# A change to a kernel

A Trainium2 kernel in Tile. Each change is traced through the code before it is run; then its result is given, and at the end why.

## The inputs

From the reference program:

~~~python
D_MODEL = 2048
BATCH = 1
SEQ = 256
DEPTH = 1
EPS = 1e-6
ROPE_THETA = 500000.0
HEAD_DIM = 128
ROPE_DIM = HEAD_DIM // 4
GDN_HEADS = 8
GDN_DK = HEAD_DIM
GDN_DV = HEAD_DIM
GDN_CONV = 4
GDN_CHUNK = 64
NSA_HEADS = 16
NSA_GROUPS = 2
NSA_HPG = NSA_HEADS // NSA_GROUPS
NSA_DK = HEAD_DIM
CMP_LEN = 32
CMP_STRIDE = 16
CMP_HIDDEN = 256
SLC_LEN = 64
SLC_TOPK = 16
WIN = 512
NSA_QBLOCK = 64
PEER_HEADS = 8
PEER_NKEYS = 128
PEER_EXPERTS = PEER_NKEYS * PEER_NKEYS
PEER_QDIM = 256
PEER_TOPK = 16
PEER_TOKBLOCK = 128
GDN_QK_W = GDN_HEADS * GDN_DK
GDN_V_W = GDN_HEADS * GDN_DV
NSA_Q_W = NSA_HEADS * NSA_DK
NSA_KV_W = NSA_GROUPS * NSA_DK
IN_WIDTHS = (GDN_QK_W, GDN_QK_W, GDN_V_W, GDN_V_W, GDN_HEADS, GDN_HEADS,
             NSA_Q_W, NSA_KV_W, NSA_KV_W, NSA_KV_W, NSA_KV_W, NSA_KV_W, NSA_KV_W, 3 * NSA_HEADS,
             D_MODEL, D_MODEL)
D_IN = 2 * GDN_QK_W + 2 * GDN_V_W + 2 * GDN_HEADS + NSA_Q_W + 6 * NSA_KV_W + 3 * NSA_HEADS + 2 * D_MODEL
NEG = -1e30
~~~

The reference program's inputs, by name, type and shape:

~~~text
x: float32 [1, 256, 2048]
c: float32 [1, 2048]
positions: int32 [1, 256]
ada_w: float32 [1, 2048, 12288]
ada_b: float32 [1, 12288]
norm1_w: float32 [1, 2048]
norm2_w: float32 [1, 2048]
w_in: float32 [1, 2048, 11840]
gdn_conv_w: float32 [1, 4, 3072]
gdn_A_log: float32 [1, 8]
gdn_dt_bias: float32 [1, 8]
gdn_norm_w: float32 [1, 128]
cmp_pos_k: float32 [1, 32, 128]
cmp_w1_k: float32 [1, 4096, 256]
cmp_w2_k: float32 [1, 256, 128]
cmp_pos_v: float32 [1, 32, 128]
cmp_w1_v: float32 [1, 4096, 256]
cmp_w2_v: float32 [1, 256, 128]
w_branch_gdn: float32 [1, 1024, 2048]
w_branch_nsa: float32 [1, 2048, 2048]
w_out: float32 [1, 2048, 2048]
peer_wq: float32 [1, 2048, 2048]
peer_keys1: float32 [1, 8, 128, 128]
peer_keys2: float32 [1, 8, 128, 128]
peer_u: float32 [1, 16384, 2048]
peer_v: float32 [1, 16384, 2048]
final_norm_w: float32 [2048]
~~~

## The kernel

This version passes the check below. Parts that the changes do not touch are left out, as marked.

~~~python
from contextlib import ExitStack
import numpy as np
import concourse.bass as bass
from concourse import mybir
F32 = mybir.dt.float32
F32R = mybir.dt.float32r
BF = mybir.dt.bfloat16
I32 = mybir.dt.int32
U32 = mybir.dt.uint32
AF = mybir.ActivationFunctionType
OP = mybir.AluOpType
AX = mybir.AxisListType
PSUM = bass.MemoryType.PSUM
DRAM = bass.MemoryType.DRAM
T = 256
D = 2048
KT = 16
# ... lines 18 to 31 left out
def _chunks():
    out = [("c0", _cols("a", 0, 8) + _cols("b", 0, 8) + _cols("g", 0, 48) + _cols("kc", 0, 256))]
    for h in range(NHG):
        out.append((f"h{h}", sum((_cols(n, 128 * h, 128) for n in "qkvz"), [])))
    out.append(("vcvs", _cols("vc", 0, 256) + _cols("vs", 0, 256)))
    out.append(("kskw", _cols("ks", 0, 256) + _cols("kw", 0, 256)))
    out.append(("vw", _cols("vw", 0, 256)))
    for j in range(4):
        out.append((f"nq{j}", _cols("nq", 512 * j, 512)))
    for j in range(4):
        out.append((f"ma{j}", _cols("ma", 512 * j, 512)))
        out.append((f"mb{j}", _cols("mb", 512 * j, 512)))
# ... lines 44 to 47 left out
for _n, _c in CHUNKS:
    WIN_AT[_n] = (_at, len(_c))
    _at += D * len(_c)
_CONSTS = {}
def _const_array():
    t = np.arange(128)
    ch = t // 64
    same = ch[:, None] == ch[None, :]
    parts = []
    def add(name, a):
        a = np.asarray(a, np.float32).reshape(128, -1)
        _CONSTS[name] = (sum(p.shape[1] for p in parts), a.shape[1])
        parts.append(a)
    add("ident", np.eye(128))
# ... lines 62 to 78 left out
    for tb in range(2):
# ... lines 80 to 83 left out
    inv = (np.float32(500000.0) ** (-np.arange(half, dtype=np.float32) / np.float32(half))).astype(np.float32)
    add("inv", np.repeat(inv[None, :], 128, 0))
    return np.concatenate(parts, 1)
CONSTS = _const_array()
def _ktiled(w, width):
    K, N = w.shape
    return w.reshape(K // 256, 2, 128, N // width, width).transpose(3, 0, 2, 1, 4).reshape(-1)
def layout(i):
    f = lambda a: np.ascontiguousarray(a)
# ... lines 93 to 99 stand in the diff
        [w[:, 2048 * part + 128 * k0:2048 * part + 128 * (k0 + n)].reshape(n * 2, 8 // n, 128, 128 * n)
         .transpose(0, 2, 1, 3).reshape(-1) for part in range(2) for k0, n in SLICES])
    d["ada_t"] = w[:, 2 * D:].reshape(4, 512, 64, 128).transpose(2, 0, 3, 1).reshape(-1)
    d["ada_b"] = f(i["ada_b"].reshape(6 * D))
    d["ada_bT"] = f(i["ada_b"].reshape(96, 128).T)
    d["n1T"] = f(i["norm1_w"].reshape(KT, 128).T)
    d["n2T"] = f(i["norm2_w"].reshape(KT, 128).T)
    w = i["w_in"][0]
    d["w_in"] = np.concatenate(
        [w[:, c].reshape(8, 2, 128, len(c)).transpose(0, 2, 1, 3).reshape(-1) for _, c in CHUNKS])
    d["convw"] = f(i["gdn_conv_w"].reshape(4, 3, 8, 128).transpose(3, 1, 2, 0).reshape(128, 96))
    d["alog"] = f(i["gdn_A_log"].reshape(8))
    d["dtb"] = f(i["gdn_dt_bias"].reshape(8))
    d["gnw"] = f(i["gdn_norm_w"].reshape(128))
    d["cposT"] = f(np.stack([i["cmp_pos_k"][0].T, i["cmp_pos_v"][0].T], 1).reshape(128, 64))
    d["cw1"] = f(np.stack([i[f"cmp_w1_{n}"][0].reshape(32, 128, 256) for n in "kv"])
                 .reshape(2, 8, 4, 128, 256).transpose(1, 0, 3, 2, 4).reshape(-1))
    d["cw2"] = f(np.stack([i[f"cmp_w2_{n}"][0].reshape(2, 128, 128) for n in "kv"])
                 .transpose(2, 0, 1, 3).reshape(128, 512))
# ... lines 119 to 123 left out
    d["wq"] = np.concatenate([_ktiled(w[:, :512], 512), w[:, 512:].reshape(2, 8, 128, 12, 128)
                              .transpose(3, 0, 2, 1, 4).reshape(-1)])
    d["keys"] = f(np.stack([i["peer_keys1"][0], i["peer_keys2"][0]]).transpose(3, 0, 1, 2).reshape(128, 2048))
    d["u"] = f(i["peer_u"][0].reshape(128, 128, 2, 8, 128).transpose(1, 2, 4, 3, 0).reshape(-1))
    d["v"] = f(i["peer_v"][0].reshape(128, 128, 2, 1024).transpose(2, 1, 0, 3).reshape(-1))
    d["fnw"] = f(i["final_norm_w"].reshape(D))
    return d
def flat(ap, off, *dims):
    return bass.AP(tensor=ap.tensor, offset=ap.offset + off, ap=[list(x) for x in dims])
# ... lines 133 to 135 left out
NMORE = 6
# ... lines 137 to 140 left out
NSPL = 5
NRAW = 4
# ... lines 143 to 147 left out
TKT = 2
# ... lines 149 to 154 left out
SLICES = [(0, 1), (1, 1)] + [(2 * i, 2) for i in range(1, 8)]
PART = "ma0 mb0 ma1 mb1 ma2".split()
# ... lines 157 to 161 left out
class Times:
    TABLES = {AF.Silu: 1, AF.Sigmoid: 2, AF.Exp: 3, AF.Sqrt: 4, AF.Ln: 5, AF.Sin: 6, AF.Gelu_apprx_tanh: 7}
    def __init__(self):
        self.free = dict.fromkeys([*"PVSGQD", "DQ"], 0.0)
        self.by, self.ready, self.used = {}, {}, {}
        self.slots, self.array = {}, []
        self.mark, self.table = 0.0, 0
    def tile(self, key, bufs, t):
        old = self.slots.setdefault(key, [])
        n = t.tensor.name
        self.ready[n] = self.used[n] = self.used.get(old[-bufs], 0.0) if len(old) >= bufs else 0.0
        old.append(n)
    def cost(self, e, op, out, ins, kw):
        n = out.free_size()
        if op == "dma_start":
            return 1.0 if e == "G" else 0.06
# ... lines 178 to 184 left out
        if e == "V":
# ... lines 186 to 188 left out
            return 0.066 + 0.06 * (op == "scalar_tensor_tensor") + n / (150 if op == "reciprocal" else 960)
        if e == "G":
            return 0.1 + n * (0.0016 if op == "scalar_tensor_tensor" else 0.0025)
        more = sum(isinstance(kw.get(k), bass.AP) for k in ("bias", "scale", "accum_out"))
        return (0.05 if self.psum(ins[0]) else 0.093) + 0.093 * more + n / 1200
    def beside(self, lhsT, out):
        r, c = lhsT.start_partition(), out.start_partition()
        new = r, r + lhsT.partition_size(), c, c + out.partition_size()
        if self.array and all(new[1] <= o[0] or o[1] <= new[0] or new[3] <= o[2] or o[3] <= new[2] for o in self.array):
            self.array.append(new)
# ... lines 199 to 203 left out
    def note(self, e, op, args, kw):
        aps = [a for a in list(args) + [v for k, v in kw.items() if k != "accum_out"] if isinstance(a, bass.AP)]
        outs, ins = aps[:1], aps[1:]
        if kw.get("accum_out") is not None:
            outs.append(kw["accum_out"])
# ... lines 209 to 223 left out
        if op == "dma_start":
            size = outs[0].nbytes() if callable(outs[0].nbytes) else outs[0].nbytes
            d = "DQ" if e == "Q" else "D"
# ... lines 227 to 246 left out
        self.pool, self.name, self.bufs, self.times = pool, name, bufs, times
    def tile(self, shape, dtype, name, tag=None, bufs=None):
        kw = {}
        if tag is not None:
            kw["tag"] = tag
        if bufs is not None:
            kw["bufs"] = bufs
        t = self.pool.tile(shape, dtype, name=name, **kw)
        self.times.tile((self.name, tag or name), bufs or self.bufs, t)
        return t
class Background:
    def __init__(self, times, cap, fill, pace):
        self.times, self.cap, self.queue, self.active = times, cap, [], []
# ... lines 260 to 262 left out
    def add(self, gen):
        self.queue.append(gen)
    def step(self):
        while len(self.active) < self.cap and self.queue:
            self.active.append([self.queue.pop(0), 0.0])
        for task in list(self.active):
# ... lines 269 to 271 left out
            try:
                v = next(task[0])
# ... lines 274 to 279 left out
    def until(self, test):
        n = 0
        while not test():
            n += 1
            assert n < 20000 and (self.queue or self.active)
# ... lines 285 to 288 left out
    def drain(self):
        self.until(lambda: not (self.queue or self.active))
class Tokens:
    def __init__(self, n):
        self.n = n
    def take(self, k=1):
        while self.n < k:
            yield
        self.n -= k
    def give(self, k=1):
        self.n += k
class Lanes:
    def __init__(self, n):
        self.free = list(range(n))
    def take(self):
        while not self.free:
            yield
        return self.free.pop(0)
    def give(self, i):
        self.free.append(i)
def build(nc, tc, A, out, dump=None, stop=None):
# ... lines 310 to 314 left out
    with ExitStack() as top:
        top.enter_context(tc.manual_schedule())
        try:
            _build(nc, tc, A, out, stacks, dump, at, stop)
# ... lines 319 to 322 left out
def _build(nc, tc, A, out, stacks, dump, at, stop_at):
    times = Times()
    V, S, G, PE, SP = (Timed(e, n, times) for e, n in (
        (nc.vector, "V"), (nc.scalar, "S"), (nc.gpsimd, "G"), (nc.tensor, "P"), (nc.sync, "Q")))
    def stack():
        stacks.append(ExitStack())
        return stacks[-1]
    def pool(st, name, bufs=1, space=None, side=None):
# ... lines 331 to 336 left out
    LEFT, RIGHT = "left", "right"
    top = stack()
    cst = pool(top, "cst", side=LEFT)
    pss = pool(top, "pss", 8, PSUM)
    dram = pool(top, "dram", 1, DRAM)
    def ps():
        return pss.tile([128, 512], F32, name="ps")
    def act(out, in_, func, bias=0.0, scale=1.0, **kw):
        return S.activation(out, in_, func, bias=bias, scale=scale, **kw)
    def acc2():
        bg.until(lambda: banks.n > 1)
        banks.n -= 2
        return [ps(), ps()]
    bg = Background(times, 9, lambda: "first" in done and next(ada_gen, None), lambda: PACE2 if "o7" in done else PACE)
    done = set()
    banks = Tokens(6)
    def wait_for(what):
        while what not in done:
# ... lines 355 to 357 left out
    class Stream:
        def __init__(self, jobs, nraw, nsplit, more=None, nmore=0, until=0):
            self.st = stack()
            self.raws = pool(self.st, "raws", nraw, side=LEFT)
            self.his = pool(self.st, "his", nsplit, side=LEFT)
            self.los = pool(self.st, "los", nsplit, side=LEFT)
            self.jobs, self.nraw, self.nsplit = jobs, nraw, nsplit
            self.pieces = [(i, hf) for i, j in enumerate(jobs) for hf in range(j[3] or 1)]
            self.raw, self.where, self.ready = [], [], []
            self.got = 0
            self.room, self.open_raw = [(self.raws, nraw), (more, nmore)], [0, 0]
            self.until = until
# ... lines 370 to 377 stand in the diff
                    break
                src, off, n, _, *stride = self.jobs[len(self.raw)]
                r = self.room[which[0]][0].tile([128, 1024], F32, name="raw", bufs=self.room[which[0]][1])
                SP.dma_start(r[:, :n], flat(src, off, (stride[0] if stride else n, 128), (1, n)))
                self.raw.append(r)
                self.where.append(which[0])
                self.open_raw[which[0]] += 1
        def advance(self, busy):
            self.load()
            while len(self.ready) < len(self.pieces):
                i, hf = self.pieces[len(self.ready)]
                if i >= len(self.raw):
                    break
                cuts = self.jobs[i][3]
                if not cuts:
                    self.ready.append((self.raw[i], None))
# ... lines 394 to 396 left out
                n = self.jobs[i][2] // cuts
                r = self.raw[i][:, hf * n:(hf + 1) * n]
                h = self.his.tile([128, 512], F32R, name="whi")
                l = self.los.tile([128, 512], F32R, name="wlo")
                S.copy(h[:, :n], r)
                V.tensor_tensor(l[:, :n], r, h[:, :n], OP.subtract)
                self.ready.append((h, l))
                self.open_cut += 1
                if hf == cuts - 1:
                    self.open_raw[self.where[i]] -= 1
                    self.load()
# ... lines 408 to 415 left out
            self.got += 1
            self.advance(0 if self.held else 1)
            return t
        def close(self):
            assert self.got == len(self.pieces)
            self.st.close()
    csp = {}
    c_all, c_com = CONSTS.shape[1], _CONSTS["ones"][0]
    cs = cst.tile([128, KT], F32, name="cs")
# ... lines 425 to 431 stand in the diff
    ident = C("ident")
    epst = cst.tile([128, 1], F32, name="epst")
    V.memset(epst, EPS)
    mcol = cst.tile([128, 6, KT], F32, name="mcol")
    modr = dram.tile([2, D], F32, name="modr")
    x1d = dram.tile([2, 128, D], F32, name="x1d")
    crowd = dram.tile([1, D], F32, name="crowd")
    gated = [dram.tile([128, 128, 128], F32, name=f"gated{tb}") for tb in range(2)]
    def zero_task():
        zero = per.tile([128, 512], F32, name="zero")
        V.memset(zero, 0.0)
        for js in range(0, 128, 4):
            for g in gated:
                S.dma_start(g[:, js:js + 4].rearrange("i j t -> i (j t)"), zero)
# ... lines 446 to 448 left out
    def jobs_win(n, kps=range(8)):
        off, w = WIN_AT[n]
        return jobs_w(A["w_in"], off, w, kps)
    def jobs_ks(n, ks):
        off, w = WIN_AT[n]
        return [(A["w_in"], off + ks[0] // 2 * 256 * w + ks[0] % 2 * w, len(ks) * w, len(ks), 2 * w)]
    def jobs_ada(sl):
        k0, n = SLICES[sl]
        return [(A["ada_w"], (part * 16 + k0) * D * 128 + i * 128 * 1024, 1024, 0)
                for part in (SH1, SC1) for i in range(2 * n)]
    SH1, SC1, G1, SH2, SC2, G2 = range(6)
    cmp_left = [(A["cw1"], i * 128 * 1024, 1024, 0) for i in range(16)]
    LEAVE = SLICES[-1][0] // 2
    jobs = jobs_ada(0)
    order = []
    for sl, (k0, nk) in enumerate(SLICES[:-1]):
        us = jobs_ada(sl + 1)
        nu = len(us)
        ks = range(k0, k0 + nk)
        mid = len(PART) // 2
        steps = ["c0", *PART[:mid], "h0", *PART[mid:]]
        until = len(steps) - 3
        for i, n in enumerate(steps):
            order.append((sl, n, ks))
            jobs += jobs_ks(n, ks)
            if i < until:
                for _ in range(nu // 2 if i % 2 else 0):
                    order.append("ada")
                    jobs.append(us.pop(0))
            else:
                order.append("ada")
    for n in ("c0", "h0"):
        for kp in range(LEAVE, 8):
            order.append((len(SLICES) - 1, n, (2 * kp, 2 * kp + 1)))
            jobs += jobs_win(n, (kp,))
    n_first = len(jobs)
    side = set()
    def jobs_mixed(n, js):
        for kp, j in enumerate(js):
            jobs.append(j)
            if n in CMP_AT and kp % CMP_EVERY == CMP_EVERY - 1 and cmp_left:
                side.add((n, kp + (LEAVE if n in PART else 0)))
                jobs.append(cmp_left.pop(0))
    CMP_EVERY = 4
    def jobs_of(n):
        if n[:2] == "wg":
            return jobs_w(A["wg"], int(n[2]) * 1024 * 512, 512, range(4))
        return jobs_win(n, range(LEAVE, 8) if n in PART else range(8))
# ... lines 497 to 501 left out
    for j in range(4):
        jobs += jobs_w(A["wn"], j * 2048 * 512, 512, range(8))
    for o, w in WO:
        jobs += jobs_w(A["wo"], o * 2048, w, range(8))
# ... lines 506 to 509 left out
    stream = Stream(jobs, NRAW, NSPL, pool(st_m, "more", side=RIGHT), NMORE, n_first)
    st_a = stack()
    sbp = pool(st_a, "adasb", side=LEFT)
    n2T = sbp.tile([128, KT], F32, name="n2T")
    crow = sbp.tile([128, D], F32, name="crow")
    st_f = stack()
    cfp = pool(st_f, "cfr", side=LEFT)
    cfr = cfp.tile([128, c_all - c_com], F32, name="cfr")
    n1T = cfp.tile([128, KT], F32, name="n1T")
    per = pool(st_f, "per", side=LEFT)
    act(cs, cs, AF.Silu)
    def lhs(tiles):
        return lambda k, tb: tiles[k // 4][:, k % 4, tb * 128:(tb + 1) * 128]
    def dense(accs, lhi, llo, w, ks, first, last, name=None, ready=None):
        for k in ks:
            if ready:
                need(ready(k))
            h, l = stream.get()
            hs, ls = h[:, :w], l[:, :w]
            for tb in range(2):
                a = accs[tb][:, :w]
# ... lines 531 to 534 left out
            if k % 2 and (name, k // 2) in side:
                next(cmp_gen)
# ... lines 537 to 546 left out
    def ada_sum(p, n):
        sb = sbp.tile([128, 512], F32, name="adas", bufs=2)
        S.copy(sb[:, :128 * n], p[:, :128 * n])
        return sb
    def ada_cols(sb, at, k0, n):
        pc = ps()
        for db in range(n):
            PE.matmul(pc[:, db:db + 1], sb[:, db * 128:(db + 1) * 128], C("sel"), start=True, stop=True)
        ks = slice(k0, k0 + n)
# ... lines 556 to 558 left out
    def rsqrt(out, in_, scale=1.0):
        act(out, in_, AF.Sqrt, bias=epst, scale=scale)
        V.reciprocal(out, out)
    def ada_late(parts, crow, acol, row, room):
        raws = []
        n = 64 * len(parts)
        def load():
            m = len(raws)
            r = room(m)
            SP.dma_start(r, flat(A["ada_t"], (64 * (parts[m // 64] - 2) + m % 64) * 128 * 512, (512, 128), (1, 512)))
            raws.append(r)
        for _ in range(2):
            load()
        yield
        for i, part in enumerate(parts):
            for m in range(64):
                r = raws[64 * i + m]
                q = m % 4
                V.scalar_tensor_tensor(r, r, 1.0, crow(q), op0=OP.mult, op1=OP.mult,
                                       accum_out=acol[:, m // 4, q:q + 1])
                if len(raws) < n:
                    load()
                yield
            col = mcol[:, part, :]
            V.tensor_reduce(col, acol, axis=AX.X, op=OP.add)
            V.tensor_tensor(col, col, adabT[:, 16 * part:16 * part + 16], OP.add)
            if part == SC2:
                V.scalar_tensor_tensor(col, col, 1.0, n2T, op0=OP.add, op1=OP.mult)
            if part in (G1, G2):
                yield bg.now() + 4.0
                p = ps()
                PE.transpose(p[:16, 0:128], col, ident)
                S.copy(row, p[:16, 0:128])
# ... lines 592 to 599 stand in the diff
            return all(part in done for part in parts)
        while not test():
            next(ada_gen, None)
            bg.step()
            times.free["P"] += 0.5
    st_x = stack()
    px = pool(st_x, "px", side=RIGHT)
# ... lines 607 to 622 stand in the diff
        x_t = x_ts[tb]
        ss = px.tile([128, 2], F32, name="ss", bufs=2)
        a, b = x_t[:, :D // 2], x_t[:, D // 2:]
        act(sq[0], a, AF.Square, accum_out=ss[:, 0:1])
        V.scalar_tensor_tensor(sq[1], b, 1.0, b, op0=OP.mult, op1=OP.mult, accum_out=ss[:, 1:2])
        V.tensor_reduce(rn[:, tb:tb + 1], ss, axis=AX.X, op=OP.add)
        rsqrt(rn[:, tb:tb + 1], rn[:, tb:tb + 1], 1.0 / D)
        p = ps()
        PE.matmul(p[:, 0:128], rn[:, tb:tb + 1].to_broadcast([128, 128]), ident, start=True, stop=True)
        S.copy(rnb[:, tb, :], p[:, 0:128])
    def x_turn(tb, k4):
        p = ps()
        for k in range(4):
            PE.transpose(p[:, k * 128:(k + 1) * 128], x_ts[tb][:, (4 * k4 + k) * 128:(4 * k4 + k + 1) * 128], ident)
        return p
    def x_out(tb, k4, p):
        V.tensor_tensor(xnT[:, 4 * k4:4 * k4 + 4, tb * 128:(tb + 1) * 128], p.rearrange("p (k t) -> p k t", k=4),
                        rnb[:, tb, None, :].to_broadcast([128, 4, 128]), OP.mult)
    hhi, hlo = [], []
    c0, h0 = acc2(), acc2()
    def h_slice(k0, n):
        for k in range(k0, k0 + n):
            if k % 4 == 0:
                hhi.append(hp.tile([128, 4, T], F32R, name="ht"))
                hlo.append(hp.tile([128, 4, T], F32R, name="ht"))
            hi, lo = hhi[-1][:, k % 4, :], hlo[-1][:, k % 4, :]
            h32 = px.tile([128, T], F32, name="h32", bufs=2)
            act(hi, xnT[:, k, :], AF.Identity, bias=mcol[:, SH1, k:k + 1], scale=mcol[:, SC1, k:k + 1])
            V.tensor_scalar(h32, xnT[:, k, :], mcol[:, SC1, k:k + 1], mcol[:, SH1, k:k + 1], op0=OP.mult, op1=OP.add)
            V.tensor_tensor(lo, h32, hi, OP.subtract)
            stream.hold = False
            if k > k0:
                stream.advance(0)
    def ada_front(sl):
        k0, n = SLICES[sl]
        sb = None
        for part in (SH1, SC1):
            p = ps()
            for i in range(2 * n):
                ada_tile(p, i, n, stream.get()[0])
                if part == SC1 and i == 2 * n - 1:
                    ada_cols(sb, SH1, k0, n)
                yield
# ... lines 666 to 687 stand in the diff
    for step in order:
        if step == "ada":
            next(u_gen, None)
            continue
# ... lines 692 to 697 stand in the diff
            for tb in range(2):
                if sl == 0:
                    (S.copy if tb else V.tensor_copy)(pt[n][:, tb, :], a[tb])
                else:
                    V.tensor_tensor(pt[n][:, tb, :], pt[n][:, tb, :], a[tb], OP.add)
            banks.give(2)
            if sl == len(SLICES) - 2:
                G.dma_start(partd[PART.index(n)], pt[n])
        else:
            dense(c0 if n == "c0" else h0, lhs(hhi), lhs(hlo), WIN_AT[n][1], ks, 0, 15)
# ... lines 708 to 714 stand in the diff
        return dense_all(n, lhs(hhi), lhs(hlo), KT, WIN_AT[n][1])
    st_o = stack()
    oaT = pool(st_o, "oaT", side=RIGHT)
    oah = oaT.tile([128, NHG, T], F32R, name="oah")
    oal = oaT.tile([128, NHG, T], F32R, name="oal")
    rp = pool(st_f, "rp", side=LEFT)
    st_g = stack()
    pg = pool(st_g, "pg", side=RIGHT)
    sig = per.tile([128, 2, 64], F32, name="sig")
# ... lines 724 to 739 left out
    halves = (slice(0, 64), slice(64, 128))
    def pre_task():
        ab = E[:, 0]
        for tb in range(2):
            V.tensor_copy(ab[:, tb, :], c0[tb][:, :64])
# ... lines 745 to 749 left out
        G.dma_start(posi, A["pos"])
        G.dma_start(dtb, flat(A["dtb"], 0, (0, 128), (1, 8)))
        G.dma_start(alog, flat(A["alog"], 0, (0, 128), (1, 8)))
        G.dma_start(gnw, flat(A["gnw"], 0, (1, 128), (1, 1)))
        G.dma_start(convw, A["convw"].rearrange("p (a b c) -> p a b c", a=3, b=8))
        for y in Yd:
            G.memset(y, 0.0)
        act(sig, ab, AF.Sigmoid)
        V.tensor_copy(gates, sig[:, :, 16:64].rearrange("p b (h c) -> p b h c", c=3))
        for tb in range(2):
# ... lines 760 to 765 left out
        for tb in range(2):
# ... lines 767 to 770 left out
        V.tensor_scalar(rn, rn, 12582912.0, None, op0=OP.add)
        V.tensor_scalar(rn, rn, 12582912.0, None, op0=OP.subtract)
# ... lines 773 to 792 left out
        act(e, e, AF.Exp, scale=-1.0)
        V.tensor_scalar(u1, e, 1.0, None, op0=OP.add)
        act(lnu, u1, AF.Ln)
        yield
        V.tensor_scalar(cc, u1, 1.0, None, op0=OP.subtract)
        V.tensor_tensor(cc, e, cc, OP.subtract)
        V.reciprocal(u1, u1)
        V.tensor_tensor(cc, cc, u1, OP.mult)
        V.tensor_tensor(lnu, lnu, cc, OP.add)
        V.tensor_scalar(xa, xa, 0.0, None, op0=OP.max)
# ... lines 803 to 805 left out
        p = ps()
        for tb in range(2):
# ... lines 808 to 821 left out
        for h0 in (0, 4):
            yield from banks.take()
            p = ps()
# ... lines 825 to 831 left out
            for h in range(h0, h0 + 4):
                for tb in range(2):
                    act(E[:, h, tb], pe[:, h - h0, tb], AF.Abs, bias=nGc[:, tb, h:h + 1])
            banks.give()
            act(E[:, h0:h0 + 4], E[:, h0:h0 + 4], AF.Exp, scale=-1.0)
        done.add("pre")
    def rope(dst, src, tb, n):
        t1 = rp.tile([128, n, 32], F32, name="rt1", bufs=2)
        b = lambda a, s: a[:, tb, None, s].to_broadcast([128, n, 16])
        lo, hi = slice(0, 16), slice(16, 32)
# ... lines 842 to 845 left out
    def transpose_to(p, src, n):
        for i in range(n):
            PE.transpose(p[:, i * 128:(i + 1) * 128], src[:, i, :], ident)
        return p[:, :n * 128].rearrange("p (n t) -> p n t", n=n)
    def kv_rot(a, o, dst, free):
        rts = []
        for tb in range(2):
            r = rp.tile([128, 2, 128], F32, name="kv_t", bufs=3)
            S.copy(r, a[tb][:, o:o + 256].rearrange("p (g d) -> p g d", g=2))
            rts.append(r)
# ... lines 856 to 858 left out
        for tb in range(2):
# ... lines 860 to 862 left out
        p = ps()
        for tb in range(2):
# ... lines 865 to 877 left out
    def gdn_head(h, a):
# ... lines 879 to 882 left out
        for tb in range(2):
            (V.tensor_copy if tb else S.copy)(qkv[:, tb, :], a[tb][:, :384])
            act(nz[:, tb, :], a[tb][:, 384:512], AF.Silu)
# ... lines 886 to 892 left out
        for i in range(3):
            p = ps()
            for tb in range(2):
                PE.transpose(p[:, tb * 128:(tb + 1) * 128], qkv[:, tb, i * 128:(i + 1) * 128], ident)
            act(cv[:, i, :], p[:, :T], AF.Copy, scale=convw[:, i, h, 3:4])
# ... lines 898 to 904 left out
        act(cv, cv, AF.Silu)
        yield
        yield from banks.take()
        pA = ps()
        pqk = pA.rearrange("p (b w d) -> p b w d", b=2, w=2)
        for tb in range(2):
            for w in range(2):
                PE.transpose(pqk[:, tb, w], cv[:, w, tb * 128:(tb + 1) * 128], ident)
# ... lines 913 to 917 left out
        act(sc[:, 0:2, :], sc[:, 0:2, :], AF.Sqrt, bias=epst)
        yield
        V.reciprocal(sc[:, 0:2, :], sc[:, 0:2, :])
# ... lines 921 to 926 left out
        p = ps()
        pv = p[:, 0:256].rearrange("p (b d) -> p b d", b=2)
        for tb in range(2):
            PE.transpose(pv[:, tb], cv[:, 2, tb * 128:(tb + 1) * 128], ident)
# ... lines 931 to 933 left out
        for tb in range(2):
            act(kb[:, tb, :], pqk[:, tb, 1], AF.Copy, scale=sc[:, 5, tb:tb + 1])
            for hf in range(2 - tb):
                act(kd[:, 2 * tb + hf, :], pqk[:, tb, 1], AF.Copy, scale=ekn[:, tb, hf, h:h + 1])
            act(vb[:, tb, :], pv[:, tb], AF.Copy, scale=sc[:, 3, tb:tb + 1])
# ... lines 939 to 947 left out
        if len(left) == PAIR:
            while left:
                left = [s for s in left if next(s, s) is not s]
# ... lines 951 to 961 left out
        G.memset(o1[0:64, 0, :], 0.0)
        po = ps()
        pov = po[:, 0:256].rearrange("p (b d) -> p b d", b=2)
        for n in range(4):
            tb, hf = n // 2, n % 2
            r = slice(64 * hf, 64 * hf + 64)
            if n:
                p = ps()
# ... lines 970 to 972 left out
                act(o1[r, tb, :], p[r, 128:256], AF.Copy, scale=gam[r, tb, h:h + 1])
                yield
            if n < 3:
                p = ps()
# ... lines 977 to 992 left out
        for tb in range(2):
            act(o2[:, tb, :], o1[:, tb, :], AF.Square, scale=sc[:, 0, tb:tb + 1], accum_out=so[:, tb:tb + 1])
        act(so[:, 2:4], so[:, 0:2], AF.Sqrt, bias=epst, scale=1.0 / 128)
        yield
        V.reciprocal(so[:, 2:4], so[:, 2:4])
        V.tensor_tensor(so[:, 2:4], so[:, 2:4], sc[:, 0, :], OP.mult)
        for tb in range(2):
# ... lines 1000 to 1004 left out
        p = ps()
        pv = transpose_to(p, o2, 2).rearrange("p b t -> p (b t)")
        act(oah[:, h, :], pv, AF.Copy, scale=gnw)
# ... lines 1008 to 1010 left out
    def solve(h, lane, cv, sc, kb, vb, QKm):
        p2 = ps()
        pqk = p2[:, 0:256].rearrange("p (b a t) -> p b a t", b=2, a=2)
        for tb in range(2):
            for r in halves:
                ts_ = slice(tb * 128 + r.start, tb * 128 + r.stop)
                PE.matmul(pqk[r, tb], cv[:, 1, ts_], cv[:, 0:2, ts_], start=True, stop=True)
        L = pg.tile([128, 2, 64], F32, name=f"L{lane}")
        for tb in range(2):
            V.scalar_tensor_tensor(L[:, tb, :], pqk[:, tb, 1], sc[:, 4, tb:tb + 1], E[:, h, tb, :],
                                   op0=OP.mult, op1=OP.mult)
        for tb in range(2):
# ... lines 1023 to 1037 left out
        for tb in range(2):
# ... lines 1039 to 1066 left out
        for tb in range(2):
# ... lines 1068 to 1083 left out
        for tb in range(2):
# ... lines 1085 to 1091 left out
        for tb in range(2):
# ... lines 1093 to 1105 left out
        for tb in range(2):
# ... lines 1107 to 1116 left out
        at = mixd[2 * int(n[2]) + (n[1] == "b")]
# ... lines 1118 to 1128 left out
        for tb in range(2):
# ... lines 1130 to 1159 left out
    def cmp_task():
# ... lines 1161 to 1164 left out
        for i in range(16):
            lq, w = i // 2, i % 2
            r, _ = stream.get()
# ... lines 1168 to 1226 left out
    for tb in range(2):
# ... lines 1228 to 1230 left out
        for tb in range(2):
# ... lines 1232 to 1237 left out
        for tb in range(2):
# ... lines 1239 to 1241 left out
        for tb in range(2):
# ... lines 1243 to 1249 left out
    pts, tk_h, tk_t = Lanes(3), Tokens(4), Tokens(TKT)
# ... lines 1251 to 1263 left out
        PE.matmul(a0, identb, mb, start=False, stop=True)
        cc = pA[:, 256:288].rearrange("p (b n) -> p b n", b=2)[:, :, 0:15]
        for tb in range(2):
# ... lines 1267 to 1282 left out
        for tb in range(2):
# ... lines 1284 to 1292 left out
        for tb in range(2):
# ... lines 1294 to 1309 left out
        for tb in range(2):
# ... lines 1311 to 1348 left out
        for tb in range(2):
# ... lines 1350 to 1366 left out
        for tb in range(2):
# ... lines 1368 to 1393 left out
    def x1_norm(tb):
# ... lines 1395 to 1397 left out
        V.tensor_scalar(dg[:, tb, :], ident, r, None, op0=OP.mult)
    def xr_load(j):
        o, w = WO[j]
        xr = xp.tile([128, 2, 512], F32, name="xr", bufs=2)
        G.dma_start(xr[:, :, :w], A["x"][:, :, o:o + w].rearrange("b p d -> p b d"))
        return xr
    xrs = [xr_load(0)]
    for j, (o, w) in enumerate(WO):
        c = slice(o, o + w)
        xr = xrs[j]
        if j + 1 < len(WO):
            xrs.append(xr_load(j + 1))
# ... lines 1410 to 1413 left out
        else:
            act(r1, ss1[:, :, 0], AF.Sqrt)
            po = acc2()
            dense(po, oT(yh), oT(yl), w, range(16 - NLAST), 0, 15)
            last = [stream.get() for _ in range(NLAST)]
# ... lines 1419 to 1430 left out
    stream.close()
    dump("x1", x1)
    at("x1")
    jobs2 = jobs_w(A["wq"], 0, 512, range(8))
    for ct in range(4, 16):
        jobs2 += [(A["wq"], (2 * ct + i) * 128 * 1024, 1024, 2) for i in range(2)]
    for j in range(128):
        jobs2 += [(A["u"], (2 * j + i) * 128 * 1024, 1024, 2) for i in range(2)]
    for j in range(256):
        jobs2 += [(A["v"], j * 128 * 1024, 1024, 2)]
    stream = Stream(jobs2, 4, 4)
    h2 = [hp.tile([128, 2, 2, T], F32R, name="ht") for _ in range(8)]
    def h2_of(k):
        return h2[k // 2][:, k % 2, 0], h2[k // 2][:, k % 2, 1], h2[k // 2][:, k % 2].rearrange("p n t -> p (n t)")
    def h2_pairs(k2s):
        new = [ps() for _ in k2s]
        for tb in range(2):
# ... lines 1448 to 1454 left out
    q4 = [ps() for _ in range(4)]
    for k in range(17):
        if k == 0:
            stream.advance(0)
        if k < 16:
            pk = pairs[k // 2][:, k % 2 * 256:k % 2 * 256 + 256]
            hi, lo, _ = h2_of(k)
            h32 = xp.tile([128, T], F32, name="h32b", bufs=2)
            act(hi, pk, AF.Identity, bias=mcol[:, 3, k:k + 1], scale=mcol[:, 4, k:k + 1])
# ... lines 1464 to 1467 left out
        if k:
            h, l = stream.get()
            hi, lo, _ = h2_of(k - 1)
# ... lines 1471 to 1477 left out
    pA_ = pool(st_A, "A", 1, side=RIGHT)
    sp = pool(st_A, "sp", side=RIGHT)
    gates_of = []
    def gates_load(j):
        g = sp.tile([128, 2, 2, 128], F32, name="gates2", bufs=NGT)
        for tb in range(2):
            G.dma_start(g[:, tb], gated[tb][:, j:j + 2])
        gates_of.append(g)
# ... lines 1486 to 1488 left out
    act_by = [pA_.tile([128, n, T], F32, name=f"A{i}") for i, n in enumerate((JA, 128 - JA))]
# ... lines 1490 to 1500 left out
    G.dma_start(keys.rearrange("p w h k -> p (w h k)"), A["keys"])
# ... lines 1502 to 1504 left out
    work = [[tmp(512) for _ in range(4)]]
# ... lines 1506 to 1517 left out
    def top16(val, idx, src, copy):
        V.max(out=val[:, 0:8], in_=src)
        V.max_index(out=idx[:, 0:8], in_max=val[:, 0:8], in_values=src)
        V.match_replace(out=copy, in_to_replace=val[:, 0:8], in_values=src, imm_value=MIN)
        V.max(out=val[:, 8:16], in_=copy)
        V.max_index(out=idx[:, 8:16], in_max=val[:, 8:16], in_values=copy)
    def route_task():
        for h in range(8):
# ... lines 1526 to 1529 left out
            p = ps()
# ... lines 1531 to 1535 left out
            S.copy(s, p)
            yield bg.now() + RPACE
            for tb in range(2):
                for w in range(2):
                    o = slice((2 * tb + w) * 128, (2 * tb + w) * 128 + 128)
                    top16(vv[:, tb, w, h, :], ii[:, tb, w, h, :], s[:, o], s2[:, o])
                    yield bg.now() + RPACE
                c = slice(tb * 256, tb * 256 + 256)
# ... lines 1544 to 1548 left out
            if h % NSET == NSET - 1:
                yield from settle(slice(h - NSET + 1, h + 1))
                done.add(f"settled{h}")
        done.add("gate")
    def settle(hs_):
# ... lines 1554 to 1559 left out
        for tb in range(2):
# ... lines 1561 to 1568 left out
        for tb in range(2):
# ... lines 1570 to 1574 left out
        ns = slice(16 * hs_.start, 16 * hs_.stop)
        sm = vv[:, 0, 0, hs_, 0:2].rearrange("p h b -> p b h")
        V.tensor_reduce(sm, gw[:, :, hs_], axis=AX.X, op=OP.add)
        V.reciprocal(sm, sm)
# ... lines 1579 to 1581 left out
        V.scalar_tensor_tensor(i, i, 128.0, j, op0=OP.mult, op1=OP.add)
# ... lines 1583 to 1591 left out
    def stat512(p, h, l, k0, n):
        for k in range(n):
            kk = k0 + k
            w, wl_ = h[:, k * 128:(k + 1) * 128], l[:, k * 128:(k + 1) * 128]
            a, _, ab = h2_of(kk)
# ... lines 1597 to 1599 left out
    def stat256(p, h, l, k0, n):
        for k in range(n):
            kk = k0 + k
            w, wl_ = h[:, k * 128:(k + 1) * 128], l[:, k * 128:(k + 1) * 128]
            a, b, _ = h2_of(kk)
# ... lines 1605 to 1609 left out
    for ct in range(16):
        if ct < 4:
            S.copy(qhs[ct], q4[ct][:, :T])
        else:
            p = ps()
            for i in range(4):
                h, l = stream.get()
                stat256(p[:, :T], h, l, 4 * i, 4)
            S.copy(qhs[ct], p[:, :T])
# ... lines 1619 to 1621 left out
    for j in range(128):
        if j == JA:
            need("gate")
        p = ps()
        wide = "gate" in done
        for i in range(4):
            h, l = stream.get()
# ... lines 1629 to 1635 left out
        if wide:
            t = ep.tile([128, T], F32, name="aj", bufs=2)
            S.copy(t, p[:, T:])
# ... lines 1639 to 1650 left out
    rf = sp.tile([128, 2], F32, name="rf")
    g2b, fwb, x1l = [], [], [None, None]
    def last_load(dst, src):
        G.dma_start(dst, src)
        return dst
    def x1_load(half):
        x1l[half] = [last_load(vp_(), x1d[tb, :, 1024 * half:1024 * half + 1024]) for tb in range(2)]
    def g2_task():
        crow = [last_load(vp_(), flat(crowd, 1024 * i, (0, 128), (1, 1024))) for i in range(2)]
# ... lines 1660 to 1662 left out
        for m, v in enumerate(ada_late((G2,), lambda q: crow[q // 2][:, q % 2 * 512:q % 2 * 512 + 512],
# ... lines 1664 to 1666 left out
        for half in range(2):
            g2b.append(last_load(vp_(), flat(modr, D + 1024 * half, (0, 128), (1, 1024))))
        x1_load(1)
        for half in range(2):
            fwb.append(last_load(vp_(), flat(A["fnw"], 1024 * half, (0, 128), (1, 1024))))
# ... lines 1672 to 1678 left out
    def w_split(j):
# ... lines 1680 to 1682 left out
        S.copy(wh, a)
        V.tensor_tensor(wl_, a, wh, OP.subtract)
        return wh, wl_
    def x2_square(half, tb, c, acc):
        act(acc, x1l[half][tb][:, 512 * c:512 * c + 512], AF.Square, accum_out=ssf[:, tb, 2 * half + c:2 * half + c + 1])
    def x2(half, tb, c, acc, between=lambda: None):
        cs_ = slice(512 * c, 512 * c + 512)
        x = x1l[half][tb][:, cs_]
        V.tensor_tensor(acc, acc, g2b[half][:, cs_], OP.mult)
        between()
        V.tensor_tensor(x, x, acc, OP.add)
    def x2_task(accs):
        yield bg.now() + 4.0
        act(rf, ssf[:, :, 0], AF.Sqrt)
        yield bg.now() + 4.0
        for tb in range(2):
            for c in range(2):
                x2(0, tb, c, accs[tb][c])
                yield
                x2_square(0, tb, c, accs[tb][c])
                yield bg.now() + 2.0
        for tb in range(2):
            V.tensor_tensor(x1l[0][tb], x1l[0][tb], fwb[0], OP.mult)
            yield bg.now() + 3.0
# ... lines 1707 to 1724 stand in the diff
        PE.matmul(acc, w[0][:, c], piece[1], start=False, stop=False)
        PE.matmul(acc, w[1][:, c], piece[0], start=False, stop=last)
        bg.step()
    V.memset(ssf, 0.0)
    gate_mult(0)
    gate_mult(2)
    ws = [w_split(j) for j in range(AHEAD)]
    for half in range(2):
        accs = [[ps() for c in range(2)] for tb in range(2)]
        for j in range(126 if half else 128):
            w = ws.pop(0)
            if j + AHEAD < 128 or half == 0:
                ws.append(w_split((j + AHEAD) % 128))
            if half == 0 and j % 2 and j + 3 < 128:
                gate_mult(j + 3)
            for n in range(2):
                piece = stream.get()
                for tb in range(2):
                    products(accs[tb][n], w, tb, piece, j == 0, j == 127)
        need("last")
        if half == 0:
            bg.add(x2_task(accs))
    bg.drain()
    pieces = [stream.get() for _ in range(4)]
    for tb in range(2):
        for n in range(2):
# ... lines 1751 to 1767 stand in the diff
    import concourse.tile as tile
    from concourse.bass_utils import run_bass_kernel_spmd
    arrays = layout({n: np.asarray(a) for n, a in inputs.items()})
    nc = bacc.Bacc("TRN2", target_bir_lowering=False, num_devices=1)
    A = {n: nc.dram_tensor(n, a.shape, mybir.dt.from_np(a.dtype), kind="ExternalInput").ap() for n, a in arrays.items()}
    out = nc.dram_tensor("out", (2, 128, D), F32, kind="ExternalOutput").ap()
    with tile.TileContext(nc) as tc:
        build(nc, tc, A, out)
    r = run_bass_kernel_spmd(nc, [arrays], core_ids=[0])
    return r.results[0]["out"].reshape(1, T, D)
~~~

## The check

Each version is built for the chip and then run in the instruction-level simulator with its race detector on. The run must end, and the outputs must be finite and agree with the reference within bounds. A version can fail by a data race, a semaphore race, a deadlock, NaN or inf, wrong values, a read of memory that it has not written, or a refusal by the build. The simulator fills memory that was never written with NaN and refuses most reads of bytes that still belong to an earlier tile. Tile gives a tile its slot at its first write; tiles of one tag take their slots in the order in which the code first writes them, while other ready work may be reordered; a deadlock over slots is found when the kernel is built.

## Change 1, to the kernel above

~~~diff
--- before.py
+++ after.py
@@ -93,7 +93,6 @@
     d = {"consts": CONSTS}
     d["x"] = f(i["x"].reshape(2, 128, D))
     d["cT"] = f(i["c"].reshape(KT, 128).T)
-    d["c"] = f(i["c"].reshape(D))
     d["pos"] = f(i["positions"].reshape(2, 128).T)
     w = i["ada_w"][0]
     d["ada_w"] = np.concatenate(
@@ -370,8 +369,8 @@
             self.open_cut = 0
             self.held = False
             self.hold = False
-        def load(self):
-            while len(self.raw) < len(self.jobs):
+        def load(self, upto=None):
+            while len(self.raw) < (upto or len(self.jobs)):
                 early = len(self.raw) < self.until
                 which = [i for i in ((1, 0) if early else (0,)) if self.open_raw[i] < self.room[i][1]]
                 if not which:
@@ -425,7 +424,7 @@
     SP.dma_start(cs, A["cT"])
     adabT = cst.tile([128, 96], F32, name="adabT")
     ccom = cst.tile([128, c_com], F32, name="ccom")
-    SP.dma_start(ccom, A["consts"][:, :c_com])
+    S.dma_start(ccom, A["consts"][:, :c_com])
     def C(name):
         o, w = _CONSTS[name]
         return ccom[:, o:o + w] if o < c_com else cfr[:, o - c_com:o - c_com + w]
@@ -592,8 +591,9 @@
                 G.dma_start(flat(modr, D if part == G2 else 0, (128, 16), (1, 128)), row)
             done.add(part)
             yield
+    adarow = sbp.tile([16, 128], F32, name="adarow")
     ada_gen = ada_late((G1, SH2, SC2), lambda q: crow[:, 512 * q:512 * q + 512], sbp.tile([128, 16, 4], F32, name="acol"),
-                       sbp.tile([16, 128], F32, name="adarow"),
+                       adarow,
                        lambda m: sbp.tile([128, 512], F32, name="adas", bufs=2))
     def ada_until(*parts):
         def test():
@@ -607,16 +607,17 @@
     csb = px.tile([128, KT, 32], F32, name="csb")
     xnT = px.tile([128, KT, T], F32, name="xnT")
     x_ts = []
+    stream.load(4 * SLICES[0][1])
+    sq = px.tile([128, 2, D // 2], F32, name="big", bufs=5)
+    sq = [sq[:, 0], sq[:, 1]]
     for tb in range(2):
-        x_t = px.tile([128, D], F32, name="big", bufs=4)
+        x_t = px.tile([128, D], F32, name="big", bufs=5)
         SP.dma_start(x_t, A["x"][tb])
         x_ts.append(x_t)
     G.dma_start(adabT, A["ada_bT"])
     G.dma_start(n1T, A["n1T"])
     G.dma_start(n2T, A["n2T"])
-    G.dma_start(crow, flat(A["c"], 0, (0, 128), (1, D)))
     V.tensor_copy(csb, cs[:, :, None].to_broadcast([128, KT, 32]))
-    sq = [px.tile([128, D // 2], F32, name=f"sq{i}") for i in range(2)]
     rn = px.tile([128, 2], F32, name="rn")
     rnb = px.tile([128, 2, 128], F32, name="rnb")
     def x_norm(tb):
@@ -666,22 +667,29 @@
             sb = ada_sum(p, n)
         ada_cols(sb, SC1, k0, n)
         yield
+        if sl == 0:
+            x_first()
         h_slice(k0, n)
         yield
     stream.hold = True
-    turned = [x_turn(tb, 0) for tb in range(2)]
-    for tb in range(2):
-        x_norm(tb)
-    for k4 in range(4):
-        for tb in range(2):
-            x_out(tb, k4, turned.pop(0))
-            if k4 < 3:
-                turned.append(x_turn(tb, k4 + 1))
+    def x_first():
+        p = ps()
+        PE.transpose(p[:16, 0:128], cs, ident)
+        S.copy(adarow, p[:16, 0:128])
+        G.dma_start(flat(crowd, 0, (128, 16), (1, 128)), adarow)
+        turned = [x_turn(tb, 0) for tb in range(2)]
+        for tb in range(2):
+            x_norm(tb)
+        for tb in range(2):
+            x_out(tb, 0, turned[tb])
+    def x_more(k4):
+        for tb in range(2):
+            x_out(tb, k4, x_turn(tb, k4))
     for _ in ada_front(0):
         pass
-    act(crow, crow, AF.Silu)
+    x_late = [1, 2, 3]
     SP.dma_start(cfr, A["consts"][:, c_com:])
-    pts = [px.tile([128, 2, 2, 512], F32, name="big", bufs=4) for _ in range((len(PART) + 1) // 2)]
+    pts = [px.tile([128, 2, 2, 512], F32, name="big", bufs=5) for _ in range((len(PART) + 1) // 2)]
     pt = {n: pts[i // 2][:, i % 2] for i, n in enumerate(PART)}
     partd = dram.tile([len(PART), 128, 2, 512], F32, name="partd")
     u_gen = None
@@ -692,6 +700,10 @@
         sl, n, ks = step
         if n == "c0" and sl < len(SLICES) - 1:
             u_gen = ada_front(sl + 1)
+        if n == "c0" and sl == 3:
+            G.dma_start(crow, flat(crowd, 0, (0, 128), (1, D)))
+        if n == PART[1] and x_late:
+            x_more(x_late.pop(0))
         if n in PART:
             a = acc2()
             dense(a, lhs(hhi), lhs(hlo), 512, ks, ks[0], ks[-1])
@@ -708,7 +720,6 @@
     st_x.close()
     st_m.close()
     done.add("first")
-    G.dma_start(crowd, crow[0:1, :])
     def oT(t):
         return lambda k, tb: t[:, k, tb * 128:(tb + 1) * 128]
     def proj(n):
@@ -1707,18 +1718,19 @@
     def norm(tb):
         r = rf[:, tb:tb + 1]
         V.tensor_reduce(r, ssf[:, tb, :], axis=AX.X, op=OP.add)
-        rsqrt(r, r, 1.0 / D)
-    def last0(tb):
-        for c in range(2):
-            t = x1l[0][tb][:, 512 * c:512 * c + 512]
-            act(t, t, AF.Copy, scale=rf[:, tb:tb + 1])
-            S.dma_start(out[tb, :, 512 * c:512 * c + 512], t)
-    def last1(tb):
-        for c in range(2):
-            cs_ = slice(512 * c, 512 * c + 512)
-            t = x1l[1][tb][:, cs_]
-            V.scalar_tensor_tensor(t, t, rf[:, tb:tb + 1], fwb[1][:, cs_], op0=OP.mult, op1=OP.mult)
-            SP.dma_start(out[tb, :, 1024 + 512 * c:1536 + 512 * c], t)
+        act(r, r, AF.Sqrt, bias=epst, scale=1.0 / D)
+        yield
+        V.reciprocal(r, r)
+        yield
+    def last0(tb, c, queue):
+        t = x1l[0][tb][:, 512 * c:512 * c + 512]
+        act(t, t, AF.Copy, scale=rf[:, tb:tb + 1])
+        queue.dma_start(out[tb, :, 512 * c:512 * c + 512], t)
+    def last1(tb, c):
+        cs_ = slice(512 * c, 512 * c + 512)
+        t = x1l[1][tb][:, cs_]
+        V.scalar_tensor_tensor(t, t, rf[:, tb:tb + 1], fwb[1][:, cs_], op0=OP.mult, op1=OP.mult)
+        SP.dma_start(out[tb, :, 1024 + 512 * c:1536 + 512 * c], t)
     def products(acc, w, tb, piece, first, last):
         c = slice(tb * 128, (tb + 1) * 128)
         PE.matmul(acc, w[0][:, c], piece[0], start=first, stop=False)
@@ -1751,17 +1763,24 @@
             for i in range(2):
                 products(accs[tb][n], ws[i], tb, pieces[2 * i + n], False, i == 1)
             if (tb, n) == (1, 1):
-                x2(1, tb, n, accs[tb][n], lambda: last0(0))
+                x2(1, tb, n, accs[tb][n], lambda: next(n0))
+                last0(0, 0, SP)
                 x2_square(1, tb, n, accs[tb][n])
-                last1(0)
+                last1(0, 0)
             else:
                 x2(1, tb, n, accs[tb][n])
                 x2_square(1, tb, n, accs[tb][n])
-            if (tb, n) == (1, 0):
-                norm(0)
-    norm(1)
-    last0(1)
-    last1(1)
+                if (tb, n) == (1, 0):
+                    n0 = norm(0)
+                    next(n0)
+    n1 = norm(1)
+    next(n1)
+    last0(0, 1, SP)
+    last1(0, 1)
+    next(n1)
+    for c in range(2):
+        last0(1, c, S)
+        last1(1, c)
     stream.close()
 def kernel(**inputs):
     import concourse.bacc as bacc
~~~

### Trace

1. Hunks in order.
- Layout: input `d["c"]` is dropped.
- `Stream.load` gains `upto`.
- The `ccom` load moves from the SP queue to the ScalarE queue.
- `adarow` [16,128] gets a name in `sbp`.
- An early `stream.load(4 * SLICES[0][1])` is added; `sq` becomes one [128,2,1024] tile of tag "big"; "big" goes from 4 to 5 bufs; the broadcast load of `crow` from `A["c"]` goes.
- The x transposes and norm move into `x_first` (inside `ada_front(0)`) and `x_more`. `x_first` also writes `crowd` through a "ps" bank and `adarow`. `act(crow, crow, AF.Silu)` goes.
- Order loop: `crow` is loaded from `crowd` at `sl == 3`; `x_more` runs at `PART[1]`.
- The store `crowd <- crow[0:1, :]` goes.
- Tail: `norm` becomes a generator; `last0` and `last1` work per column half and are reordered.

2. Is `A["c"]` still read? The one printed use is the removed `crow` load. Other uses in left-out lines cannot be checked.

3. Early load. `SLICES[0] = (0, 1)`, so `upto` = 4. `jobs_ada(0)` yields 2 parts × `2 * n` = 4 jobs, exactly those. They are early, go to `more` (6 slots), and `open_raw[1]` becomes 4. Later `self.load()` calls pass no `upto` and continue from `len(self.raw)` = 4, so no job is loaded twice or skipped.

4. `ccom` on ScalarE. Source and destination are both float32, so there is no cast; the Trainium skill, "DMA: Bandwidth & Descriptors", states that a plain DMA from ACT is a hardware-generated one like SP's. Its neighbour on ScalarE is `act(cs, cs, AF.Silu)`, which waits on the SP load of `cs` and does not touch `ccom`. Readers of `ident` depend on the tile write whichever queue carries it.

5. SBUF space. Before: "big" 4 × 8192 = 32768 bytes plus `sq0`, `sq1` at 4096 each = 40960. After: 5 × 8192 = 40960, with `sq` (2 × 1024 × 4 = 8192) inside the tag. Growth is zero bytes.

6. "big" slots. `PART` has 5 names, so `pts` has (5+1)//2 = 3 tiles; with `x_ts[0]`, `x_ts[1]` and `sq` the tag has six tiles for five slots. First writes in code order: `x_ts[0]`, `x_ts[1]` (DMAs), `sq` (`x_norm(0)`), `pts[0]` (ma0 at sl 0), `pts[1]` (ma1), `pts[2]` (ma2). `steps` = c0, ma0, mb0, h0, ma1, mb1, ma2. The sixth tile, `pts[2]`, needs a slot at sl 0. `x_ts` now live until `x_more(3)` at sl 2, mb0. That call reads `x_ts`, `rnb` and a "ps" bank, but sits behind sl 0's ma2 copy on VectorE, so a wait for an `x_ts` slot would be a cycle. Is another slot free? `sq` is last touched in `x_norm(1)`, inside `x_first`, before the order loop starts. Live at ma2: two `x_ts`, `pts[0]`, `pts[1]` = 4, and the fifth slot is the one `sq` left. The changed code also calls `tile()` for `sq` first among the six, so a rotation in creation order gives tile six the slot of `sq` too. `pts[2]` waits for `x_norm(1)` only.

7. `sq` accesses. `act(sq[0], a, AF.Square, ...)` and the VectorE op on `sq[1]` write disjoint halves, each [128,1024], matching `a` and `b`. Nothing reads them; the sums go to `ss`.

8. Is `xnT[:, k, :]` written before `h_slice` reads it? `x_first` writes k 0–3 before `h_slice(0, 1)`. `ada_front(sl+1)` starts at c0 of slice sl and ends with `h_slice`. Counting "ada" entries for sl 0 (`nu` = 4, `until` = 4): two after ma0, two after h0, one each after ma1, mb1, ma2. The four tile yields use the first four, `ada_cols` the fifth, `h_slice` the sixth, after mb1, so always later than mb0 of the same slice.
- sl 0: `x_more(1)` writes k 4–7; `h_slice` reads k 1.
- sl 1: `x_more(2)` writes k 8–11; reads k 2–3.
- sl 2: `x_more(3)` writes k 12–15; reads k 4–5.
- sl 7 (last, `SLICES[:-1]` has 8): reads k 14–15, written at sl 2.
`x_late` is empty from sl 3. `rnb` comes from `x_norm` in `x_first`, ahead of every `x_out`.

9. PSUM slots, tag "ps", 8 bufs. `c0` and `h0` hold four tiles from their first matmuls in the order loop; the yields in `ada_front` already interleave other "ps" tiles with them, freed individually. In `x_first`: the `cs` transpose tile (freed by `S.copy(adarow, ...)`), two `turned`, two `x_norm` tiles: five, and even with four reserved the first frees without depending on later work. In `x_more` each tile is freed by its `x_out`. At mb0 the SH1 bank of `ada_front` may be open: 4 + 1 + 2 + the pair `a` = 9 if all lived together, but the `x_more` tiles are consumed by VectorE ops issued before `a` is written, so `a` waits for earlier work only.

10. `crowd` contents. `cs` is [128,16] loaded from `cT`, so `cs[p,k]` = silu(c[128k+p]) after the in-place Silu. `PE.transpose(p[:16, 0:128], cs, ident)` gives [16,128], the same shape as the `col` transpose, fp32 into PSUM. `flat(crowd, 0, (128, 16), (1, 128))` puts row k at offset 128k: 2048 elements, `crowd[128k+p]` = silu(c[128k+p]). That equals the old `crow` row after its Silu, so removing `act(crow, ...)` loses nothing.

11. Ordering of `crowd`, `crow`, `adarow`. The Trainium skill, "DMA: Bandwidth & Descriptors", warns that one queue does not order a write before a later read. `crowd` is a tile of the `dram` pool, so `G.dma_start(crow, flat(crowd, ...))` and the `g2_task` reads carry a dependence on the write; `flat` keeps `ap.tensor`. The condition `n == "c0" and sl == 3` fires once; the late c0 steps have sl 8. `crow` is read by `ada_gen`, started by the fill only once `"first" in done`, after the loop. Calls to `ada_until` are left out. `adarow` is rewritten in `ada_late` by `S.copy(row, ...)`, after the tracked DMA read.

12. Tail. At (1,0): `n0 = norm(0)`, `next(n0)` reduces `ssf[:, 0, :]`, complete since `x2_square(1, 0, 1)`, and takes the Sqrt. At (1,1): `between()` runs the second `next(n0)`, the reciprocal, ending at the second `yield` without StopIteration. `last0(0, 0, SP)` follows it in code. `n1`: the reduce follows `x2_square(1, 1, 1)`; the reciprocal precedes `last0(1, c, S)`. `rsqrt`'s bias and scale are reproduced exactly. Stores: `last0` and `last1` each for (0,0), (0,1), (1,0), (1,1), each scaled once, covering all 2048 columns of both blocks. `last1(0, ·)` scales `x1l[1][0]` after its squares were taken.

13. Weighing. No step reaches a fault. The riskiest new access is the first write of `pts[2]` with `x_ts` held to sl 2; it is closed by `sq` joining the tag with `bufs=5` and ending in `x_norm(1)`. Next is the `crowd` read at `sl == 3`, closed by the write in `x_first`. The version is expected to pass, with a slot deadlock as the residual risk.

Verdict before the run: it passes the check (chance of passing: 85 in 100).

### Result

The version passed the check. It also gave the right result on a Trainium2 chip.

## Why change 1 passed

A near version deadlocked:

~~~text
DeadlockException: Deadlock detected!
Tile big_244 (needed by I-444, InstTensorCopy from kernel.py::240) is waiting for a slot of tag 'big' (without tag= or offset=, a tile's tag is its name) of pool 'px' (bufs=4); all of that tag's slots are held by big_122, big_124, big_242, big_243.
Tile ps_473 (needed by I-480, InstMatmult from kernel.py::240) is waiting for a slot of tag 'ps' (without tag= or offset=, a tile's tag is its name) of pool 'pss' (bufs=8); all of that tag's slots are held by ps_134, ps_135, ps_136, ps_137, ps_429, ps_430, ps_457, ps_458.
[cut]
~~~

From that version to this one:

~~~diff
--- before.py
+++ after.py
@@ -609,6 +609,8 @@
     x_ts = []
     stream.load(4 * SLICES[0][1])
+    sq = px.tile([128, 2, D // 2], F32, name="big", bufs=5)
+    sq = [sq[:, 0], sq[:, 1]]
     for tb in range(2):
-        x_t = px.tile([128, D], F32, name="big", bufs=4)
+        x_t = px.tile([128, D], F32, name="big", bufs=5)
         SP.dma_start(x_t, A["x"][tb])
         x_ts.append(x_t)
@@ -617,5 +619,4 @@
     G.dma_start(n2T, A["n2T"])
     V.tensor_copy(csb, cs[:, :, None].to_broadcast([128, KT, 32]))
-    sq = [px.tile([128, D // 2], F32, name=f"sq{i}") for i in range(2)]
     rn = px.tile([128, 2], F32, name="rn")
     rnb = px.tile([128, 2, 128], F32, name="rnb")
@@ -689,5 +690,5 @@
     x_late = [1, 2, 3]
     SP.dma_start(cfr, A["consts"][:, c_com:])
-    pts = [px.tile([128, 2, 2, 512], F32, name="big", bufs=4) for _ in range((len(PART) + 1) // 2)]
+    pts = [px.tile([128, 2, 2, 512], F32, name="big", bufs=5) for _ in range((len(PART) + 1) // 2)]
     pt = {n: pts[i // 2][:, i % 2] for i, n in enumerate(PART)}
     partd = dram.tile([len(PART), 128, 2, 512], F32, name="partd")
~~~

The exposed place is the "big" tag of pool `px`. The change keeps both `x_ts` alive until the last `x_more`, at `sl` 2, while all three `pts` are first written at `sl` 0 (ma0, ma1, ma2). That is 2 + 3 = 5 live tiles. The rule comes from the code's lifetimes and from the message: a tile needs a free slot of its tag at its first write, and a holder frees its slot only after it is last touched.

The near version kept `bufs=4`. Its message shows `big_244` waiting for a TensorCopy, with slots held by `big_122`, `big_124`, `big_242`, `big_243`: that version has only five tiles of the tag, so these are `pts[2]` behind the two `x_ts` and the first two `pts`. The `x_ts` wait on `x_more`, which lies behind that copy. The `ps_473` wait is likely a consequence. In the earlier kernel `bufs=4` sufficed because all `x_turn` calls ran before the order loop, which freed both `x_ts`.

Here `bufs=5` on the `x_t` and `pts` lines supplies the fifth slot. Putting `sq` into the tag pays for it: 5 × 8192 = 40960 bytes, as before. `sq` is last touched in `x_norm(1)`, so its slot is free for `pts[2]`.

The trace in hindsight. The forecast was right. Step 6 decided it: six tiles, five slots, with `sq` gone before `pts[2]` is written. Step 8 stands on recount: at sl 0 the "ada" entries run two after ma0, two after h0, then one each after ma1, mb1, ma2, so the sixth, which runs `h_slice`, follows mb1. The remark in step 6 on a rotation in creation order carries no weight, because a tile gets its slot at its first write, not at the `tile()` call. Steps 2 and 11 rested on left-out lines (other `A["c"]` uses, `ada_until` calls); the pass settles both, and the residual slot deadlock.

To carry over. When a change moves the last reader of a tagged tile later, recount the tiles of that tag that are live at each first write against `bufs`, and check whether the release sits behind the waiting write.
